# Reordering of the vector-engine program in the merge phase: the early-tile residual and mix split, and the closing routing rounds

A Trainium2 kernel in raw Bass, reviewed for correctness before it was run.

## The reference

~~~python
import math
import jax, jax.numpy as jnp
from jax import lax
import numpy as np
D_MODEL = 1024
BATCH = 1
SEQ = 256
DEPTH = 1
DEC_BATCH = 1
DEC_SEQ = 1024
PAST_LEN = 128
A_HEADS = 8
A_HEAD_DIM = 64
A_WIDTH = A_HEADS * A_HEAD_DIM
A_CONV = 5
A_CHUNK = 64
B_GROUPS = ((128, 1), (512, 4), (2048, 16))
B_HEADS_PER_GROUP = 4
B_HEADS = B_HEADS_PER_GROUP * len(B_GROUPS)
B_HEAD_DIM = 64
B_WIDTH = B_HEADS * B_HEAD_DIM
B_OUT_WIDTH = B_HEADS_PER_GROUP * B_HEAD_DIM
B_BLOCK = 64
N_EXPERTS = 16
D_EXPERT = 1024
CAPACITY_FACTOR = 2
EPS = 1e-6
NEG = -1e30
SPLIT_POINTS = (3 * A_WIDTH,
                4 * A_WIDTH,
                4 * A_WIDTH + 2 * A_HEADS,
                4 * A_WIDTH + 4 * A_HEADS,
                4 * A_WIDTH + 4 * A_HEADS + 3 * B_WIDTH)
IN_WIDTH = 4 * A_WIDTH + 4 * A_HEADS + 3 * B_WIDTH + 2 * D_MODEL
kernel_name = "hybrid_deltanet_dilated_attn_ec_moe_encoder"
def rmsnorm(x, g):
    xf = x.astype(jnp.float32)
    y = xf * lax.rsqrt(jnp.mean(xf * xf, axis=-1, keepdims=True) + EPS)
    return (y * g.astype(jnp.float32)).astype(x.dtype)
def l2norm(x):
    xf = x.astype(jnp.float32)
    return xf * lax.rsqrt(jnp.sum(xf * xf, axis=-1, keepdims=True) + EPS)
def alibi_slopes():
    return jnp.asarray(2.0 ** (-8.0 * np.arange(1, B_HEADS + 1) / B_HEADS), dtype=jnp.float32)
def centred_depthwise_conv(x, w):
    c = x.shape[-1]
    pad = (A_CONV - 1) // 2
    return lax.conv_general_dilated(x, w.astype(x.dtype)[:, None, :], window_strides=(1,),
                                    padding=[(pad, pad)], dimension_numbers=('NWC', 'WIO', 'NWC'),
                                    feature_group_count=c)
def gated_delta_chunked(q, k, v, g, beta):
    bn, s, h, dk = q.shape
    dv = v.shape[-1]
    n = s // A_CHUNK
    f32 = jnp.float32
    def to_chunks(t):
        return t.astype(f32).reshape(bn, n, A_CHUNK, h, -1).transpose(1, 0, 3, 2, 4)
    qc = to_chunks(q) * (dk ** -0.5)
    kc, vc = to_chunks(k), to_chunks(v)
    gc = g.astype(f32).reshape(bn, n, A_CHUNK, h).transpose(1, 0, 3, 2)
    bc = beta.astype(f32).reshape(bn, n, A_CHUNK, h).transpose(1, 0, 3, 2)
    gcum = jnp.cumsum(gc, axis=-1)
    idx = jnp.arange(A_CHUNK)
    causal = idx[:, None] >= idx[None, :]
    strict = idx[:, None] > idx[None, :]
    decay = jnp.where(causal, jnp.exp(jnp.minimum(gcum[..., :, None] - gcum[..., None, :], 0.0)), 0.0)
    kb = kc * bc[..., None]
    lower = jnp.where(strict, jnp.einsum('nbhcd,nbhed->nbhce', kb, kc) * decay, 0.0)
    tmat = lower + jnp.eye(A_CHUNK, dtype=f32)
    rhs = jnp.concatenate([vc * bc[..., None], kb * jnp.exp(gcum)[..., None]], axis=-1)
    sol = lax.linalg.triangular_solve(tmat, rhs, left_side=True, lower=True, unit_diagonal=True)
    u, w = sol[..., :dv], sol[..., dv:]
    attn_intra = jnp.where(causal, jnp.einsum('nbhcd,nbhed->nbhce', qc, kc) * decay, 0.0)
    def step(state, inp):
        q_i, k_i, u_i, w_i, a_i, g_i = inp
        v_new = u_i - jnp.einsum('bhcd,bhdv->bhcv', w_i, state)
        o = (jnp.einsum('bhcd,bhdv->bhcv', q_i * jnp.exp(g_i)[..., None], state)
             + jnp.einsum('bhce,bhev->bhcv', a_i, v_new))
        g_last = g_i[..., -1]
        state = (state * jnp.exp(g_last)[..., None, None]
                 + jnp.einsum('bhcd,bhcv->bhdv', k_i * jnp.exp(g_last[..., None] - g_i)[..., None], v_new))
        return state, o
    state0 = jnp.zeros((bn, h, dk, dv), f32)
    _, o = lax.scan(step, state0, (qc, kc, u, w, attn_intra, gcum))
    return o.transpose(1, 0, 3, 2, 4).reshape(bn, s, h, dv)
def dilated_window_attention(q, k, v, window, dilation, slopes):
    bn, s, h, dh = q.shape
    side = window // (2 * dilation)
    length = s // dilation
    nb = -(-length // B_BLOCK)
    lp = nb * B_BLOCK
    bd = bn * dilation
    def to_phases(t):
        t = t.astype(jnp.float32).reshape(bn, length, dilation, h, dh).transpose(0, 2, 1, 3, 4)
        return jnp.pad(t.reshape(bd, length, h, dh), ((0, 0), (0, lp - length), (0, 0), (0, 0)))
    def neighbours(t):
        tb = jnp.pad(t, ((0, 0), (B_BLOCK, B_BLOCK), (0, 0), (0, 0))).reshape(bd, nb + 2, B_BLOCK, h, dh)
        return jnp.concatenate([tb[:, :-2], tb[:, 1:-1], tb[:, 2:]], axis=2)
    qb = to_phases(q).reshape(bd, nb, B_BLOCK, h, dh)
    kb = neighbours(to_phases(k))
    vb = neighbours(to_phases(v))
    qpos = jnp.arange(nb)[:, None] * B_BLOCK + jnp.arange(B_BLOCK)[None, :]
    kpos = (jnp.arange(nb)[:, None] - 1) * B_BLOCK + jnp.arange(3 * B_BLOCK)[None, :]
    delta = kpos[:, None, :] - qpos[:, :, None]
    valid = (jnp.abs(delta) <= side) & (kpos[:, None, :] >= 0) & (kpos[:, None, :] < length)
    dist = (jnp.abs(delta) * dilation).astype(jnp.float32)
    scores = (jnp.einsum('bnqhd,bnkhd->bhnqk', qb, kb) * (dh ** -0.5)
              - slopes[:, None, None, None] * dist)
    scores = jnp.where(valid, scores, NEG)
    lse = jax.nn.logsumexp(scores, axis=-1)
    p = jnp.exp(scores - lse[..., None])
    o = jnp.einsum('bhnqk,bnkhd->bnqhd', p, vb).reshape(bd, lp, h, dh)[:, :length]
    lse = lse.transpose(0, 2, 3, 1).reshape(bd, lp, h)[:, :length]
    o = o.reshape(bn, dilation, length, h, dh).transpose(0, 2, 1, 3, 4).reshape(bn, s, h, dh)
    lse = lse.reshape(bn, dilation, length, h).transpose(0, 2, 1, 3).reshape(bn, s, h)
    return o, lse
def token_mixer(hn, w_in, conv_w, a_log, dt_bias, a_norm, w_proj_a, w_proj_b, w_out):
    bn, s, _ = hn.shape
    dt = hn.dtype
    proj = jnp.einsum('bsd,dc->bsc', hn, w_in)
    qkv_a, z, beta_raw, alpha_raw, qkv_b, gates = jnp.split(proj, SPLIT_POINTS, axis=-1)
    qkv_a = jax.nn.silu(centred_depthwise_conv(qkv_a, conv_w))
    qa, ka, va = [t.reshape(bn, s, A_HEADS, A_HEAD_DIM) for t in jnp.split(qkv_a, 3, axis=-1)]
    qa, ka = l2norm(qa), l2norm(ka)
    beta = jax.nn.sigmoid(beta_raw.astype(jnp.float32)).reshape(bn, s, 2, A_HEADS)
    g = (-jnp.exp(a_log.astype(jnp.float32))
         * jax.nn.softplus(alpha_raw.astype(jnp.float32).reshape(bn, s, 2, A_HEADS) + dt_bias.astype(jnp.float32)))
    o_fwd = gated_delta_chunked(qa, ka, va, g[:, :, 0], beta[:, :, 0])
    flip = lambda t: jnp.flip(t, axis=1)
    o_bwd = flip(gated_delta_chunked(flip(qa), flip(ka), flip(va), flip(g[:, :, 1]), flip(beta[:, :, 1])))
    oa = rmsnorm(o_fwd + o_bwd, a_norm) * jax.nn.silu(z.astype(jnp.float32).reshape(bn, s, A_HEADS, A_HEAD_DIM))
    ya = jnp.einsum('bsc,cd->bsd', oa.reshape(bn, s, A_WIDTH).astype(dt), w_proj_a)
    qb, kb, vb = [t.reshape(bn, s, B_HEADS, B_HEAD_DIM) for t in jnp.split(qkv_b, 3, axis=-1)]
    slopes = alibi_slopes()
    outs, lses = [], []
    for gi, (window, dilation) in enumerate(B_GROUPS):
        hs = slice(gi * B_HEADS_PER_GROUP, (gi + 1) * B_HEADS_PER_GROUP)
        o_g, lse_g = dilated_window_attention(qb[:, :, hs], kb[:, :, hs], vb[:, :, hs], window, dilation, slopes[hs])
        outs.append(o_g)
        lses.append(lse_g)
    weights = jax.nn.softmax(jnp.stack(lses, axis=0), axis=0)
    ob = jnp.sum(weights[..., None] * jnp.stack(outs, axis=0), axis=0)
    yb = jnp.einsum('bsc,cd->bsd', ob.reshape(bn, s, B_OUT_WIDTH).astype(dt), w_proj_b)
    gate_a, gate_b = jnp.split(jax.nn.sigmoid(gates), 2, axis=-1)
    return jnp.einsum('bsd,de->bse', gate_a * ya + gate_b * yb, w_out)
def expert_choice_ffn(hn, w_router, w_gate, w_up, w_down):
    bn, s, d = hn.shape
    t = bn * s
    cap = (CAPACITY_FACTOR * t) // N_EXPERTS
    xt = hn.reshape(t, d)
    aff = jax.nn.softmax(jnp.einsum('td,de->te', xt, w_router).astype(jnp.float32), axis=-1)
    gate, idx = lax.top_k(aff.T, cap)
    xe = xt[idx]
    hdn = jax.nn.silu(jnp.einsum('ecd,edf->ecf', xe, w_gate)) * jnp.einsum('ecd,edf->ecf', xe, w_up)
    ye = jnp.einsum('ecf,efd->ecd', hdn, w_down) * gate[..., None].astype(hn.dtype)
    y = jnp.zeros_like(xt).at[idx.reshape(-1)].add(ye.reshape(-1, d))
    return y.reshape(bn, s, d)
def run_trunk(x, norm_mix, w_in, conv_w, a_log, dt_bias, a_norm, w_proj_a, w_proj_b, w_out,
              norm_ffn, w_router, w_gate, w_up, w_down, norm_final):
    for l in range(DEPTH):
        x = x + token_mixer(rmsnorm(x, norm_mix[l]), w_in[l], conv_w[l], a_log[l], dt_bias[l], a_norm[l],
                            w_proj_a[l], w_proj_b[l], w_out[l])
        x = x + expert_choice_ffn(rmsnorm(x, norm_ffn[l]), w_router[l], w_gate[l], w_up[l], w_down[l])
    return rmsnorm(x, norm_final)
def setup_inputs(seed: int = 0) -> dict:
    key = jax.random.key(seed)
    ks = jax.random.split(key, 20)
    f32 = jnp.float32
    nrm = lambda k, shape, scale: jax.random.normal(k, shape, f32) * scale
    dt0 = jnp.exp(jax.random.uniform(ks[6], (DEPTH, 2, A_HEADS), f32, math.log(1e-3), math.log(1e-1)))
    return {
        "x_prompt": nrm(ks[0], (BATCH, SEQ, D_MODEL), 1.0),
        "x_sample": nrm(ks[1], (DEC_BATCH, DEC_SEQ, D_MODEL), 1.0),
        "norm_mix": 1.0 + nrm(ks[2], (DEPTH, D_MODEL), 0.02),
        "w_in": nrm(ks[3], (DEPTH, D_MODEL, IN_WIDTH), D_MODEL ** -0.5),
        "conv_w": nrm(ks[4], (DEPTH, A_CONV, 3 * A_WIDTH), A_CONV ** -0.5),
        "a_log": jnp.log(jax.random.uniform(ks[5], (DEPTH, 2, A_HEADS), f32, 1.0, 16.0)),
        "dt_bias": dt0 + jnp.log(-jnp.expm1(-dt0)),
        "a_norm": 1.0 + nrm(ks[7], (DEPTH, A_HEAD_DIM), 0.02),
        "w_proj_a": nrm(ks[8], (DEPTH, A_WIDTH, D_MODEL), A_WIDTH ** -0.5),
        "w_proj_b": nrm(ks[9], (DEPTH, B_OUT_WIDTH, D_MODEL), B_OUT_WIDTH ** -0.5),
        "w_out": nrm(ks[10], (DEPTH, D_MODEL, D_MODEL), D_MODEL ** -0.5),
        "norm_ffn": 1.0 + nrm(ks[11], (DEPTH, D_MODEL), 0.02),
        "w_router": nrm(ks[12], (DEPTH, D_MODEL, N_EXPERTS), D_MODEL ** -0.5),
        "w_gate": nrm(ks[13], (DEPTH, N_EXPERTS, D_MODEL, D_EXPERT), D_MODEL ** -0.5),
        "w_up": nrm(ks[14], (DEPTH, N_EXPERTS, D_MODEL, D_EXPERT), D_MODEL ** -0.5),
        "w_down": nrm(ks[15], (DEPTH, N_EXPERTS, D_EXPERT, D_MODEL), D_EXPERT ** -0.5),
        "norm_final": 1.0 + nrm(ks[16], (D_MODEL,), 0.02),
    }
def reference(x_prompt, x_sample, norm_mix, w_in, conv_w, a_log, dt_bias, a_norm, w_proj_a, w_proj_b,
              w_out, norm_ffn, w_router, w_gate, w_up, w_down, norm_final):
    y_prompt = run_trunk(x_prompt, norm_mix, w_in, conv_w, a_log, dt_bias, a_norm, w_proj_a, w_proj_b, w_out,
                         norm_ffn, w_router, w_gate, w_up, w_down, norm_final)
    y_sample = run_trunk(x_sample, norm_mix, w_in, conv_w, a_log, dt_bias, a_norm, w_proj_a, w_proj_b, w_out,
                         norm_ffn, w_router, w_gate, w_up, w_down, norm_final)
    return (y_prompt, y_sample)
_drawn_inputs = setup_inputs
def setup_inputs(seed=0):
    import zlib
    import numpy as np
    out = dict(_drawn_inputs(seed))
    spreads = {}
    factors = {'norm_mix': 2.969, 'a_norm': 4.656, 'norm_ffn': 3.375, 'norm_final': 2.861}
    for name, (base, spread) in spreads.items():
        noise = np.random.default_rng([zlib.crc32(name.encode()), seed]).standard_normal(out[name].shape)
        drawn = base * np.exp(spread * noise) if base else spread * noise
        out[name] = __import__('jax').numpy.asarray(drawn.astype(out[name].dtype))
    for name, factor in factors.items():
        out[name] = (out[name] * factor).astype(out[name].dtype)
    return out
~~~

## The kernel before

This version passed the check below.

Parts that the change does not touch are left out, as marked.

~~~python
from contextlib import ExitStack, contextmanager
from dataclasses import dataclass
import numpy as np
import concourse.bass as bass
from concourse import mybir
ALU = mybir.AluOpType
ACT = mybir.ActivationFunctionType
F32 = mybir.dt.float32
U32 = mybir.dt.uint32
AX = mybir.AxisListType
P = 128
D = 1024
KT = D // P
TS, TP = 1024, 256
T = TS + TP
NT = T // P
CHUNKS = ((0, 512), (512, 512), (1024, 256))
CONV = 5
RAW = T + 6
EPS = 1e-6
A_TILES = 12
TOK_COLS = 3360
TOK_BLOCK = 336
TOK_BLOCKS = TOK_COLS // TOK_BLOCK
@contextmanager
def signals(nc):
    held = []
    def signal(name):
        held.append(nc.alloc_semaphore(name))
# ... lines 30 to 33 left out
HEADS, HD = 8, 64
CH = 64
STEPS = T // CH
S_STEPS = TS // CH
# ... lines 38 to 63 left out
LN_AND_EXP = "natural_log_exp_and_others"
CHUNK_TILES = 4
def channel_weights(nc, ctx):
    sb = lambda n, d: ctx.enter_context(nc.sbuf_tensor(n, [P, 2, KT, P], d))
    sem = nc.alloc_semaphore
    return ChannelWeights(sb("ch_w", F32), sb("ch_w_rounded", F32R), sb("ch_w_rest", F32R), [sem(f"ch_w_ready{b}") for b in range(2)], sem("ch_w_rounded"), sem("ch_w_split"),
                          ctx.enter_context(nc.psum_tensor("ch_wide", [P, 2, 2, 512], F32)), sem("ch_proj_done"))
# ... lines 71 to 74 left out
def phase_norm(nc, io, nT, nT_lo, ident, weights, spare):
    with ExitStack() as ctx:
        sb = lambda n, s, d=F32: ctx.enter_context(nc.sbuf_tensor(n, s, d))
        ps = lambda n, s: ctx.enter_context(nc.psum_tensor(n, s, F32))
        sem = ctx.enter_context(signals(nc))
        SPARE_TILES = 3
# ... lines 81 to 89 left out
        GROUPED = [(0,), (1,), *((t, t + 1) for t in range(2, NT, 2))]
# ... lines 91 to 205 left out
CH_TILES = 24
GAP = T + 2
PAD = 64
QK_COLS = PAD + TS + PAD + TP + PAD
GROUPS = (1, 4, 16)
def phase_channels(nc, io, dr, nT, nT_lo, ident, weights, tokens):
    with ExitStack() as ctx:
        sb = lambda n, s, d=F32: ctx.enter_context(nc.sbuf_tensor(n, s, d))
        ps = lambda n, s: ctx.enter_context(nc.psum_tensor(n, s, F32))
# ... lines 215 to 248 left out
        KN_STORES = 4
# ... lines 250 to 471 left out
GH = 4
WIN = 2 * P
OUT_W = GH * HD + 2 * GH
V_ROWS = QK_COLS
UNIT_HEADS = [2 * (s % 2) + s // 2 for s in range(GH)]
LOADED_AHEAD = 3
UNITS = 3 * NT
MIXER_AT = (4, 5, 6)
BEGUN_AT = (7, 8)
ORDER = (*range(TS // P, NT), *range(TS // P))
V_RING = 5
V_BLOCKS = NT + 2
# ... lines 484 to 493 left out
def phase_attention(nc, io, dr, ident, spare, begun, load_mixer_first):
    with ExitStack() as ctx:
        sb = lambda n, s, d=F32: ctx.enter_context(nc.sbuf_tensor(n, s, d))
        ps = lambda n, s: ctx.enter_context(nc.psum_tensor(n, s, F32))
# ... lines 498 to 546 left out
        FIRST_TABLES = [bias_of(ORDER[0], g) for g in range(3)]
        OTHER_TABLES = []
# ... lines 549 to 731 left out
BIASES = 8
PICKED = ((0, 0), (1, 0), (TS // P - 1, 0), (0, 1), (1, 1), (0, 2), (TS // P, 1), (TS // P, 2))
SLOPES = [float(x) for x in (2.0 ** (-8.0 * np.arange(1, 13) / 12)).astype(np.float32)]
# ... lines 735 to 749 left out
BLK = 32
FAR = (slice(0, BLK), slice(P - BLK, P))
NEAR = (slice(BLK, 2 * BLK), slice(2 * BLK, 3 * BLK))
NH = HEADS
# ... lines 754 to 757 left out
BETA_AT, ALPHA_AT, V_AT, Z_AT, GATE_AT = 0, 16, 32, 800, 1312
COLS = 5 * HEADS
GROUP_COUNT = TOK_BLOCKS * NT
VALUES_BEFORE = 3
def step_at(s):
    return 21 + 15 * s // 4
class TokenWeights:
    def __init__(self, nc, ctx):
        sb = lambda n, s, d=F32: ctx.enter_context(nc.sbuf_tensor(n, s, d))
# ... lines 767 to 770 left out
        self.loaded = nc.alloc_semaphore("tk_w_ready")
        self.rounded_done = nc.alloc_semaphore("tk_w_first_rounded")
        self.split_done = nc.alloc_semaphore("tk_w_first_split")
        self.rows_stored = nc.alloc_semaphore("ch_rows_stored")
def phase_tokens(nc, io, dr, nT, nT_lo, ident, tokens):
    with ExitStack() as ctx:
        sb = lambda n, s, d=F32: ctx.enter_context(nc.sbuf_tensor(n, s, d))
        ps = lambda n, s: ctx.enter_context(nc.psum_tensor(n, s, F32))
        sem = ctx.enter_context(signals(nc))
        BANKS = 4
        PARTS = 4
# ... lines 782 to 791 left out
        DCOLS_AT = 4 * NT * 2 * HEADS
        PACKED_AT = DCOLS_AT + NT * 2 * COLS
        TRI_AT = PACKED_AT + NT * 32
# ... lines 795 to 848 left out
        LAQ_STORES = 5
        SLOTS_N = range(GROUP_COUNT + 4)
# ... lines 851 to 1190 left out
BATCH = 4
TOKEN_BATCHES = 3
BATCH_STRIDE = 5
LATE_GROUPS = STEPS // BATCH - TOKEN_BATCHES
BLOCK = BLK * BLK
TERMS = (BLK // 2) * (BLK // 2)
PART_ROWS = (0, 8, 15, 22, BLK - 1)
# ... lines 1198 to 1250 left out
RING = 4
# ... lines 1252 to 1259 left out
LOADED_EARLY = 2
LOADS = 10
DELTA_SHAPES = dict(at=[P, NH, CH], kq=[P, NH, 2 * CH], off=[P, NH, BLK], x0=[P, NH, BLK], x1=[P, NH, BLK], kv=[P, 2, NH, HD])
# ... lines 1263 to 1282 left out
class EarlyLoads:
# ... lines 1284 to 1293 left out
    CONSTANTS = 16 * 4
# ... lines 1295 to 1304 left out
def early_loads(nc, ctx):
    sb = lambda n, shape: ctx.enter_context(nc.sbuf_tensor(n, shape, F32))
# ... lines 1307 to 1309 left out
    return EarlyLoads(**of, cols=cols, spread=spread, const_in=nc.alloc_semaphore("dl_const_in"), loaded=[nc.alloc_semaphore(f"dl_loaded{b}") for b in range(LOADED_EARLY)])
AHEAD_STEPS = RING - 1
MIXER_STEPS = (4, 7, 10, 13)
FIRST_TILE_STEP = STEPS - 3
def phase_delta(nc, io, dr, ident, begun, load_mixer, first_tile):
    with ExitStack() as ctx:
        sb = lambda n, s, d=F32: ctx.enter_context(nc.sbuf_tensor(n, s, d))
        ps = lambda n, s: ctx.enter_context(nc.psum_tensor(n, s, F32))
# ... lines 1318 to 1569 left out
EXPERTS = 16
CAP_S, CAP_P = 2 * TS // EXPERTS, 2 * TP // EXPERTS
SLOTS = CAP_S + CAP_P
HALF = 512
MIXER_WEIGHTS = len(MIXER_AT) + len(MIXER_STEPS)
def next_place(nc):
    return -(-nc.sbuf_base // 32) * 32
def shared_weights(nc, ctx, io):
    held_at = next_place(nc)
    held = ctx.enter_context(nc.sbuf_tensor("weights", [P, HELD, KT, PIECE], F32))
    wide = [held[:, n:n + 2].rearrange("p s k c -> p (s k c)").rearrange("p (k c) -> p k c", c=D) for n in range(0, HELD, 2)]
    mixer = wide[0], wide[1][:, 0:2], wide[2:]
    mixer_ready = nc.alloc_semaphore("mixer_weights_ready")
    mixer_rest_ready = nc.alloc_semaphore("mixer_rest_ready")
    w_loaded = [nc.alloc_semaphore(f"expert_weights_{n}_loaded") for n in range(HELD)]
# ... lines 1585 to 1596 left out
GANG = 4
GANGS = EXPERTS // GANG
QUARTERS = P // CAP_P
QUARTER = D // QUARTERS
class FirstTile:
    def __init__(self, nc, ctx, held):
        sb = lambda n, s: ctx.enter_context(nc.sbuf_tensor(n, s, F32))
# ... lines 1604 to 1617 left out
        self.loaded, self.eps_set, self.summed, self.squared, self.mean, self.dm, self.silu, self.ln, self.rstd, self.exp, self.gate_done, self.on_done, self.weighted_done = (
            nc.alloc_semaphore(f"ft_{n}") for n in names)
    LOADS = 6
# ... lines 1621 to 1685 left out
LAST = 5
ROUNDS = CAP_S // 8
PROMPT_ROUNDS = CAP_P // 8
LOW_TILES = 5
LOW_W, HIGH_W = LOW_TILES * P, TS - LOW_TILES * P
ROWS_H, ROWS_P = slice(0, EXPERTS), slice(32, 32 + EXPERTS)
LOW_AT_ONCE = {9: (0, 0, 1, 2), 10: (1, 1, 2, 3)}
LAST_SAMPLE = TS // P - 1
class Routing:
    def __init__(self, nc, ctx):
        sb = lambda n, s, d=F32: ctx.enter_context(nc.sbuf_tensor(n, s, d))
# ... lines 1697 to 1701 left out
def phase_merge(nc, io, dr, ident, weights, weights_ready, rest_ready, load_rest, load_ahead, first_tile, routing, held_at):
    with ExitStack() as ctx:
        sb = lambda n, s, d=F32: ctx.enter_context(nc.sbuf_tensor(n, s, d))
        ps = lambda n, s: ctx.enter_context(nc.psum_tensor(n, s, F32))
# ... lines 1706 to 1758 left out
        S = {n: sem(f"mg_{n}") for n in (
# ... lines 1760 to 1766 left out
        hn_stored = [sem(f"mg_hn_stored{b}") for b in range(2)]
        def has(tile):
            return 0 <= tile < NT
        with nc.Block() as block:
            @block.sync
            def _(sp):
# ... lines 1773 to 1788 left out
                for c in range(NT + LAST):
                    if c >= 1 and has(c + 1):
                        load(c + 1)
                    if c == 1:
                        for dst, src in ((fgain[:], io["norm_ffn"].partition_broadcast(P)), (wr[:], io["w_router"].rearrange("(k p) c -> p k c", p=P))):
                            sp.dma_start(dst, src).then_inc(S["const"], 16)
                    if has(c - 4):
                        t = c - 4
                        r = slice(t * P, t * P + P)
# ... lines 1798 to 1800 left out
                        sp.dma_start(dr["hn"][r, :], hn[:, t % 2]).then_inc(hn_stored[t % 2], 16)
                    if has(c - 1):
                        t = c - 1
                        if t >= 2:
# ... lines 1805 to 1816 left out
            def _(pool):
# ... lines 1818 to 1849 left out
                def add_residual(t):
                    b = t % 2
                    pool.wait_ge(x_loaded[b], 16 * (t // 2 + 1))
                    for h in range(2):
                        cols = slice(h * 512, h * 512 + 512)
                        pool.wait_ge(S["out_copied"], 2 * (t - BY_POOL) + h + 1)
                        pool.tensor_tensor(x2[:, b, cols], x2[:, b, cols], xin[:, b, cols], ALU.add).then_inc(S["x2"], 1)
                add_gated(BY_POOL)
                for t in range(BY_POOL, NT):
                    if t + 1 < NT:
                        add_gated(t + 1)
                    add_residual(t)
            @block.tensor
            def _(pe):
# ... lines 1864 to 1894 left out
                def project_out(t, h, ks=range(KT)):
                    cols = slice(h * 512, h * 512 + 512)
                    if h == 0:
                        pe.wait_ge(S["mix_t"], t + 1)
                    if t <= BY_POOL:
                        pe.wait_ge(S["x2"], 2 * (t - 1) + h + 1)
                    else:
                        pe.wait_ge(S["out_copied"], 2 * (t - 1 - BY_POOL) + h + 1)
                    if t == 1:
                        pe.wait_ge(S["wo_rounded"], KT)
# ... lines 1905 to 1965 left out
                for c in range(4, NT + LAST):
                    if has(c - 2):
                        project_in(c - 2, 0)
                    if has(c - 3) and c != NT + 2:
                        turn_mix(c - 3)
                    if has(c - 2):
                        project_in(c - 2, 1)
                    if 0 <= c - 5 < LAST_SAMPLE:
                        turn_affinities(c - 5)
                    if c - 4 == LAST_SAMPLE:
# ... lines 1976 to 1983 left out
                        continue
                    if has(c - 3):
                        project_out(c - 3, 0)
                    if c == NT + 3:
                        pe.wait_ge(S["gb"], 2 * NT)
                        wait_busy(BUSY_NORMED)
                    if has(c - 4):
                        turn_normed(c - 4)
                    if c == NT + 3:
                        wait_busy(BUSY_COPY)
                    if has(c - 1):
                        turn_in(c - 1)
                    if has(c - 3):
                        project_out(c - 3, 1)
                    if has(c - 4):
                        if 0 <= c - 5 < TS // P:
                            pe.wait_ge(S["aff_taken"], c - 4)
# ... lines 2001 to 2021 left out
            def _(act):
# ... lines 2023 to 2052 left out
                for c in range(1, NT + LAST):
                    if has(c - 4):
                        t, b = c - 4, c % 2
                        if t >= BY_POOL:
                            copy_out(t)
                        act.wait_ge(S["x2"], 2 * (t + 1))
# ... lines 2059 to 2065 left out
                        act.activation(st[b][:, 66:67], st[b][:, 65:66], ACT.Exp, scale=-0.5).then_inc(S["rstd_x"], 1)
                    if has(c - 5) and c != last_sample:
                        exponentials(c - 5)
                    if has(c - 3) and 3 < c != last_sample:
                        mix_out(c - 3)
                    if has(c) and c >= 1:
                        b = c % 2
                        act.wait_ge(inputs[b], 64 * (c // 2 + 1))
# ... lines 2074 to 2090 left out
                    if c == 1:
                        open_gates(1)
                        act.preload_act_table_set(LN_AND_EXP)
                    if has(c - 4):
                        act.wait_ge(S["hn_turned"], c - 3)
                        act.copy(hn_t[:], wide_turned[:]).then_inc(S["hn_t"], 1)
                    if c == last_sample - 1:
                        exponentials(c - 4)
                        mix_out(c - 2)
                    if has(c - 1) and c >= 2:
                        turned_out(c - 1)
                    if c == 2:
# ... lines 2103 to 2105 left out
            def _(dve):
# ... lines 2107 to 2111 left out
                def gated(t, h):
                    b, cols, n = t % 2, slice(h * 512, h * 512 + 512), 2 * t + h + 1
                    if h == 0 and t == 0:
                        dve.wait_ge(first_tile.gate_done, 1)
                    elif h == 0:
                        dve.wait_ge(S["sig"], t + 1)
                        if t >= 2:
                            dve.wait_ge(S["out_done"], 2 * (t - 1))
                    dve.wait_ge(S["y_done"], 2 * n - 1)
                    dve.tensor_tensor(mix[:, b, cols], y[:, 0, :], gate(t)[:, cols], ALU.mult).then_inc(S["ga"], 1)
                    dve.wait_ge(S["y_done"], 2 * n)
                    gate_b = gate(t)[:, D + h * 512:D + h * 512 + 512]
                    dve.tensor_tensor(gate_b, y[:, 1, :], gate_b, ALU.mult).then_inc(S["gb"], 1)
                    if t >= BY_POOL:
                        return
                    dve.wait_ge(S["ga"], n)
                    dve.wait_ge(S["gb"], n)
                    one("mixed", n, dve.tensor_tensor(mix[:, b, cols], mix[:, b, cols], gate_b, ALU.add))
                def split_mix(t):
                    dve.wait_ge(S["mix_t"], t + 1)
                    rest(dve, mix_rest(t), wide_turned[:], mix_rounded(t)).then_inc(S["mix_rest"], 1)
                def split_output(k):
                    dve.wait_ge(S["wo_rounded"], k + 1)
                    dve.wait_ge(S["wo_used"], k + 1)
                    rest(dve, wo_rest(k), wo_whole(k), wo_rounded[:, k]).then_inc(S["wo_rest_dve"], 1)
                def statistics(t):
                    b = t % 2
                    s = lambda lo, n: st[b][:, lo:lo + n]
                    dve.wait_ge(S["sq"], t + 1)
                    dve.tensor_reduce(s(8, 8), od[:, b, 0].rearrange("p (h c) -> p h c", h=HEADS), AX.X, ALU.add).then_inc(S["sumsq"], 1)
                    dve.wait_ge(inputs[b], 64 * (t // 2 + 1))
                    m = att[:, b, :, GH * HD:GH * HD + GH]
                    one("m1", t + 1, dve.tensor_tensor(s(28, 4), m[:, 0, :], m[:, 1, :], ALU.max))
                    one("m2", t + 1, dve.tensor_tensor(s(28, 4), s(28, 4), m[:, 2, :], ALU.max))
                    e = s(16, 12).rearrange("p (g h) -> p g h", g=3)
                    dve.tensor_tensor(e, m, s(28, 4).unsqueeze(1).to_broadcast([P, 3, GH]), ALU.subtract).then_inc(S["dm"], 1)
                def weighted(t):
                    b = t % 2
                    s = lambda lo, n: st[b][:, lo:lo + n]
                    den = att[:, b, :, GH * HD + GH:OUT_W]
                    e = s(16, 12).rearrange("p (g h) -> p g h", g=3)
                    ed = s(32, 12).rearrange("p (g h) -> p g h", g=3)
                    dve.wait_ge(S["eatt"], t + 1)
                    one("ed", t + 1, dve.tensor_tensor(ed, e, den, ALU.mult))
                    one("den", t + 1, dve.tensor_reduce(s(44, 4), ed.rearrange("p g h -> p h g"), AX.X, ALU.add))
                    one("rden", t + 1, dve.reciprocal(s(44, 4), s(44, 4)))
                    one("wgt", t + 1, dve.tensor_tensor(ed, e, s(44, 4).unsqueeze(1).to_broadcast([P, 3, GH]), ALU.mult))
                    for g in range(3):
                        heads = att[:, b, g, 0:GH * HD].rearrange("p (h c) -> p h c", h=GH)
                        last = dve.tensor_tensor(heads, heads, s(32 + GH * g, GH).unsqueeze(2).to_broadcast([P, GH, HD]), ALU.mult)
                    one("wv", t + 1, last)
                    if t >= 2:
                        dve.wait_ge(S["on_turned"], t - 1)
                    one("ob_done", t + 1, dve.tensor_reduce(ob[b][:], att[:, b, :, 0:GH * HD].rearrange("p g c -> p c g"), AX.X, ALU.add))
                def residual(t, h):
                    b, cols = t % 2, slice(h * 512, h * 512 + 512)
                    if h == 0:
                        dve.wait_ge(x_loaded[b], 16 * (t // 2 + 1))
                        if t >= 2:
                            dve.wait_ge(S["hn"], t - 1)
                            dve.wait_ge(x2_stored[b], 16 * (t // 2))
                    if t == 0:
                        dve.wait_ge(S["wo_used"], KT)
                    else:
                        dve.wait_ge(S["out_done"], 2 * t + h + 1)
                    dve.tensor_tensor(x2[:, b, cols], out[:, h, :], xin[:, b, cols], ALU.add).then_inc(S["x2"], 1)
                def normed(t):
                    b = t % 2
                    dve.wait_ge(S["rstd_x"], t + 1)
                    if t == 0:
                        dve.wait_ge(S["const"], 32)
                    if t >= 2:
                        dve.wait_ge(S["hn_turned"], t - 1)
                        dve.wait_ge(hn_stored[b], 16 * (t // 2))
                    dve.scalar_tensor_tensor(out=hn[:, b], in0=x2[:, b], scalar=st[b][:, 66:67], in1=fgain[:], op0=ALU.mult, op1=ALU.mult).then_inc(S["hn"], 1)
                def highest(t):
                    o = t % 2
                    dve.wait_ge(S["logits"], t + 1)
                    one("lmax", t + 1, dve.tensor_reduce(st[o][:, 68:69], logit, AX.X, ALU.max))
                    dve.tensor_scalar(st[o][:, 69:70], st[o][:, 68:69], -1.0, None, ALU.mult).then_inc(S["lneg"], 1)
                def affinities(t):
                    o = t % 2
                    dve.wait_ge(S["lexp"], t + 1)
                    one("lrec", t + 1, dve.reciprocal(st[o][:, 71:72], st[o][:, 70:71]))
                    dve.tensor_scalar(aff[:, t, :], st[o][:, 72:88], st[o][:, 71:72], None, ALU.mult).then_inc(S["aff"], 1)
                def take_affinities(t):
                    dve.wait_ge(S["aff_turned"], t + 1)
                    if t < LOW_TILES:
                        dst, src = low_aff[:, t * P:(t + 1) * P], aff_turned[ROWS_H, :]
                    elif t < TS // P:
                        dst, src = high_aff[ROWS_H, (t - LOW_TILES) * P:(t - LOW_TILES + 1) * P], aff_turned[ROWS_H, :]
                    else:
                        dst, src = high_aff[ROWS_P, (t - TS // P) * P:(t - TS // P + 1) * P], aff_turned[ROWS_P, :]
                    if t == LOW_TILES:
                        dve.wait_ge(S["filled"], 1)
                    one("aff_taken", t + 1, dve.tensor_copy(dst, src))
                low_rounds, high_rounds = [0], [0]
                def low_best(count):
                    for r in range(low_rounds[0], low_rounds[0] + count):
                        cols = slice(8 * r, 8 * r + 8)
                        one("low_ranked", 2 * r + 1, dve.max(out=low_val[:, cols], in_=low_aff[:]))
                        found = dve.max_index(out=low_idx[:, cols], in_max=low_val[:, cols], in_values=low_aff[:])
                        if r < ROUNDS - 1:
                            one("low_ranked", 2 * r + 2, dve.match_replace(out=low_aff[:], in_to_replace=low_val[:, cols], in_values=low_aff[:], imm_value=-1.0))
                        else:
                            found.then_inc(S["low_ranked"], 1)
                            dve.wait_ge(S["low_ranked"], 2 * r + 2)
                    low_rounds[0] += count
                def high_best(count):
                    for r in range(high_rounds[0], high_rounds[0] + count):
                        rows = ROWS_H if r < ROUNDS - PROMPT_ROUNDS else slice(0, ROWS_P.stop)
                        cols = slice(8 * r, 8 * r + 8)
                        one("ranked", 2 * r + 1, dve.max(out=high_val[rows, cols], in_=high_aff[rows]))
                        found = dve.max_index(out=high_idx[rows, cols], in_max=high_val[rows, cols], in_values=high_aff[rows])
                        if r < ROUNDS - 1:
                            one("ranked", 2 * r + 2, dve.match_replace(out=high_aff[rows], in_to_replace=high_val[rows, cols], in_values=high_aff[rows], imm_value=-1.0))
                        else:
                            found.then_inc(S["ranked"], 1)
                            dve.wait_ge(S["ranked"], 2 * r + 2)
                    high_rounds[0] += count
                gated(0, 0)
                gated(0, 1)
                for c in range(1, NT + 1):
                    low_n, low_a, low_b, low_c = LOW_AT_ONCE.get(c, (0, 0, 0, 0))
                    if has(c - 5):
                        highest(c - 5)
                    low_best(low_n)
                    if has(c - 4):
                        normed(c - 4)
                    if has(c - 5):
                        affinities(c - 5)
                    if has(c - 2) and c > 2 and c != 4:
                        gated(c - 2, 0)
                    if c == 3:
                        split_output(DVE_SPLITS[0])
                    if has(c):
                        statistics(c)
                    if has(c - 3) and c > 3:
                        split_mix(c - 3)
                    low_best(low_a)
                    if has(c - 2) and c > 2:
                        gated(c - 2, 1)
                    if c == 3:
                        split_output(DVE_SPLITS[1])
                        gated(2, 0)
                    if has(c - 5):
                        take_affinities(c - 5)
                    low_best(low_b)
                    if has(c):
                        weighted(c)
                    if has(c - 3) and c - 3 < BY_POOL:
                        residual(c - 3, 0)
                    low_best(low_c)
                    if has(c - 3) and c - 3 < BY_POOL:
                        residual(c - 3, 1)
                highest(LAST_SAMPLE - 1)
                low_best(1)
                normed(LAST_SAMPLE)
                affinities(LAST_SAMPLE - 1)
                gated(NT - 1, 0)
                split_mix(NT - 2)
                low_best(1)
                gated(NT - 1, 1)
                take_affinities(LAST_SAMPLE - 1)
                low_best(2)
                highest(LAST_SAMPLE)
                affinities(LAST_SAMPLE)
                low_best(1)
                take_affinities(LAST_SAMPLE)
                split_mix(NT - 1)
                high_best(4)
                normed(NT - 2)
                high_best(2)
                low_best(ROUNDS - low_rounds[0])
                high_best(5)
                highest(NT - 2)
                normed(NT - 1)
                affinities(NT - 2)
                high_best(1)
                take_affinities(NT - 2)
                highest(NT - 1)
                affinities(NT - 1)
                dve.wait_ge(S["low_ranked"], 2 * ROUNDS)
                dve.tensor_copy(low_at[:], low_idx[:]).then_inc(S["merge"], 1)
                dve.wait_ge(S["merge"], 1)
                dve.tensor_scalar(low_at[:], low_at[:], float(LOW_W), None, ALU.subtract).then_inc(S["merge"], 1)
                high_best(ROUNDS - PROMPT_ROUNDS - high_rounds[0])
                take_affinities(NT - 1)
                high_best(PROMPT_ROUNDS)
                merges = [2]
                def merge_step(ins):
                    merges[0] += 1
                    one("merge", merges[0], ins)
                opposite = high_val[ROWS_H, ::-1]
                dve.tensor_copy(high_at[:], high_idx[ROWS_H, ::-1])
                dve.tensor_copy(prompt_at[:], high_idx[ROWS_P, CAP_S - CAP_P:])
                dve.tensor_copy(prompt_val[:], high_val[ROWS_P, CAP_S - CAP_P:]).then_inc(S["prompt_listed"], 1)
                merge_step(dve.tensor_tensor(from_low[:], low_val[:], opposite, ALU.is_ge))
                dve.tensor_scalar(prompt_at[:], prompt_at[:], float(TS), None, ALU.add).then_inc(S["prompt_listed"], 1)
                merge_step(dve.tensor_tensor(low_at[:], low_at[:], high_at[:], ALU.subtract))
                merge_step(dve.tensor_tensor(low_at[:], low_at[:], from_low[:], ALU.mult))
                dve.tensor_tensor(best[:], low_val[:], opposite, ALU.max)
                merge_step(dve.scalar_tensor_tensor(out=low_at[:], in0=low_at[:], scalar=float(LOW_W), in1=high_at[:], op0=ALU.add, op1=ALU.add))
                dve.wait_ge(S["prompt_listed"], 2)
                for q in range(QUARTERS):
                    dve.tensor_scalar(quarter_at[:, q], prompt_at[:], float(QUARTERS), float(q), ALU.mult, ALU.add).then_inc(S["quartered"], 1)
                dve.wait_ge(S["listed"], 1)
                dve.tensor_copy(routing.gang_idx[:], prompt_listed[:, 48:48 + GANGS])
                dve.wait_ge(S["listed"], 2)
                dve.tensor_copy(routing.sample_idx[:], listed[:, 0:16])
                dve.tensor_copy(routing.gain_s[:], listed[:, 16:32])
                dve.tensor_copy(routing.gain_p[:], prompt_listed[:, 64:80])
                dve.wait_ge(S["listed"], 3)
                dve.tensor_copy(routing.quarter_idx[:], quarter_listed[:, 0:16])
MERGE_STEPS = 6
POOL_SPLITS = {2: (0, 1), 3: (2, 3), 4: (4, 5)}
DVE_SPLITS = (6, 7)
BY_POOL = NT - 3
BUSY_NORMED, BUSY_COPY, BUSY_TURNED, BUSY_RANKS, BUSY_GATHER, BUSY_ROUNDED = 16, 4, 4, 16, 12, 8
DE = 1024
FT = DE // P
PIECE = 2 * P
NP = 3 * KT // 2
WIDE = 1024
HALVES = 2
HALF_TILES = FT // HALVES
HELD = 8
SPLIT = 5
AHEAD = 3
PLACES = 10
LAST_E = EXPERTS - 1
FINAL_SLOTS = NT // 2
FINAL_FIRST = 2
FINAL_SQUARES = {6: (0, 1), 7: (2, 3), 10: (4, 5), 11: (6, 7, 8, 9)}
def phase_experts(nc, io, dr, ident, held, w_loaded, routing, y):
    with ExitStack() as ctx:
        sb = lambda n, s, d=F32: ctx.enter_context(nc.sbuf_tensor(n, s, d))
        ps = lambda n, s: ctx.enter_context(nc.psum_tensor(n, s, F32))
        sem = ctx.enter_context(signals(nc))
        more = sb("ex_weights", [P, PLACES - HELD, KT, PIECE])
        w_hi = sb("ex_w_rounded", [P, SPLIT, 2, WIDE], F32R)
        w_lo = sb("ex_w_rest", [P, SPLIT, 2, WIDE], F32R)
        sample_idx, gang_idx, quarter_idx, gain_s, gain_p = (routing.sample_idx, routing.gang_idx, routing.quarter_idx, routing.gain_s, routing.gain_p)
        xs = sb("ex_xs", [CAP_S, D])
        xp = sb("ex_xp", [GANG * CAP_P, D])
        xpt = sb("ex_xpt", [P, 2, KT, GANG * CAP_P])
        xt = sb("ex_xt", [P, KT, 2, CAP_S], F32R)
        sg = sb("ex_sg", [P, HALF_TILES, P])
        sgp = sb("ex_sgp", [P, P])
        h = sb("ex_h", [P, HALF_TILES, P])
        hp = sb("ex_hp", [P, P])
        ht = sb("ex_ht", [P, FT, 2, CAP_S], F32R)
        hpt = sb("ex_hpt", [P, FT, CAP_P])
        ys = sb("ex_ys", [CAP_S, D])
        yp = sb("ex_yp", [P, QUARTER])
        fold = sb("fn_fold", [P, CAP_P])
        quarter_gain = sb("fn_quarter_gain", [P, QUARTER])
        ss = sb("fn_ss", [P, 3, NT + 2])
        fgain, squares = xp, xs
        xall = held[:, FINAL_FIRST:FINAL_FIRST + FINAL_SLOTS].rearrange("p s k c -> p (s k c)").rearrange("p (t c) -> p t c", c=D)
        s_acc = ps("ex_s_acc", [P, HALVES, 2, 512])
        y_acc = ps("ex_y_acc", [P, 2, 512])
        p_acc = ps("ex_p_acc", [P, HALVES, 2, P])
        yp_acc = ps("ex_yp_acc", [P, 2, QUARTER])
        flat = lambda t: t.rearrange("p b c -> p (b c)")
        hidden = lambda f, side: flat(s_acc[:, f]).rearrange("p (t s c) -> p t s c", s=2, c=P)[:, :, side]
        x_turned_to = s_acc[:, 0]
        turned_to = lambda f: flat(y_acc) if f == 0 else flat(s_acc[:, 1])
        place = lambda i: held[:, i % PLACES] if i % PLACES < HELD else more[:, i % PLACES - HELD]
        raw = lambda i: place(i).rearrange("p k c -> p (k c)").rearrange("p (k c) -> p k c", k=2)
        at = lambda e, n: NP * e + n
        quarters = lambda t: t.rearrange("t (q c) -> (t q) c", q=QUARTERS)
        gathered, prompt_gathered, scattered = sem("ex_gathered"), sem("ex_prompt_gathered"), sem("ex_scattered")
        w_rounded, w_split = sem("ex_w_rounded_done"), sem("ex_w_split")
        w_in = [*w_loaded, *(sem(f"ex_w_in{n}") for n in range(HELD, PLACES))]
        used, s_done = sem("ex_used"), sem("ex_s_done")
        x_turned, xt_hi, xt_lo = sem("ex_x_turned"), sem("ex_xt_hi"), sem("ex_xt_lo")
        xp_turned, xpt_low, xpt_high = sem("ex_xp_turned"), sem("ex_xpt_low"), sem("ex_xpt_high")
        silu_s, silu_p, h_s, h_p = sem("ex_silu_s"), sem("ex_silu_p"), sem("ex_h_s"), sem("ex_h_p")
        h_turned, hp_turned = sem("ex_h_turned"), sem("ex_hp_turned")
        ht_hi, ht_lo, hpt_out = sem("ex_ht_hi"), sem("ex_ht_lo"), sem("ex_hpt_out")
        y_out = sem("ex_y_out")
        fn_loaded = [sem(f"fn_loaded{k}") for k in range(FINAL_SLOTS)]
        fn_gain_in, fn_folded = sem("fn_gain_in"), sem("fn_folded")
        fn_sumsq, fn_mean, fn_inverse, fn_rstd = sem("fn_sumsq"), sem("fn_mean"), sem("fn_inverse"), sem("fn_rstd")
        fn_scaled, fn_stored = sem("fn_scaled"), sem("fn_stored")
        base_gathered = sem("fn_base_gathered")
        ys_added, yp_added, ys_squared, yp_squared, yp_summed = (sem(f"fn_{n}") for n in ("ys_added", "yp_added", "ys_squared", "yp_squared", "yp_summed"))
        rows_mean, rows_inverse, rows_rstd, rows_scaled = (sem(f"fn_rows_{n}") for n in ("mean", "inverse", "rstd", "scaled"))
        rows_stored = sem("fn_rows_stored")
        H = NT // FINAL_SLOTS
        def opens(e):
            return e % GANG == GANG - 1 and e + 1 < EXPERTS
        with nc.Block() as block:
            @block.sync
            def _(sp):
                for i in range(HELD, NP * EXPERTS):
                    if i >= PLACES:
                        sp.wait_ge(used, i - PLACES + 1)
                    sp.dma_start(place(i), io["w_expert"][i // NP, i % NP]).then_inc(w_in[i % PLACES], 16)
                sp.wait_ge(xp_turned, GANGS)
                sp.dma_start(fgain[:], io["norm_final"].partition_broadcast(P)).then_inc(fn_gain_in, 16)
                for q in range(QUARTERS):
                    sp.dma_start(quarter_gain[q * CAP_P:(q + 1) * CAP_P], io["norm_final"][:, q * QUARTER:(q + 1) * QUARTER].partition_broadcast(CAP_P)).then_inc(fn_gain_in, 16)
                sp.wait_ge(scattered, 32 * LAST_E)
                for k in range(FINAL_SLOTS):
                    sp.wait_ge(used, NP * EXPERTS - PLACES + k + 1)
                    sp.dma_start(xall[:, 2 * k:2 * k + 2, :], dr["x2"][2 * k * P:2 * (k + 1) * P].rearrange("(t p) c -> p t c", p=P)).then_inc(fn_loaded[k], 16)
                for t in range(NT):
                    sp.wait_ge(fn_scaled, t + 1)
                    sp.dma_start(y[t * P:(t + 1) * P, :], xall[:, t, :]).then_inc(fn_stored, 16)
                sp.wait_ge(fn_stored, 16 * NT)
            @block.gpsimd
            def _(pool):
                def gather(e):
                    if e >= 1:
# ... lines 2428 to 2724 left out
def layer(nc, io, y):
    dram = lambda n, s, d=F32: nc.dram_tensor(n, s, d, kind="Internal").ap()
# ... lines 2727 to 2734 left out
    with nc.sbuf_tensor("identity", [P, P], F32) as ident:
        with nc.sbuf_tensor("normed", [P, KT, T], F32R) as normed, nc.sbuf_tensor("normed_rest", [P, KT, T], F32R) as normed_lo:
# ... lines 2737 to 2786 left out
def kernel(**inputs):
# ... lines 2788 to 2791 left out
    io = {n[3:]: nc.dram_tensor(n, a.shape, mybir.dt.from_np(a.dtype), kind="ExternalInput").ap() for n, a in arrays.items()}
    y = nc.dram_tensor("y", [T, D], F32, kind="ExternalOutput").ap()
# ... lines 2794 to 2797 left out
~~~

## The change

The change reorders work on the vector engine so that other engines get their inputs sooner and gaps are filled. At trip 3 the residual of tile 0 now comes before the gating of tile 2, and the mix split of tile 1 moves up from trip 4, so ScalarE and TensorE can start the next steps earlier. Near the end, the ranking rounds of the upper sample half are redistributed. The last tile's logit maximum is issued before the previous tile's affinities are copied out, so that copy overlaps the exponentials on ScalarE.

~~~diff
--- before.py
+++ after.py
@@ -2245,25 +2245,28 @@
                     if c == 3:
                         split_output(DVE_SPLITS[0])
                     if has(c):
                         statistics(c)
-                    if has(c - 3) and c > 3:
+                    if has(c - 3) and c > 4:
                         split_mix(c - 3)
                     low_best(low_a)
                     if has(c - 2) and c > 2:
                         gated(c - 2, 1)
                     if c == 3:
                         split_output(DVE_SPLITS[1])
+                        residual(0, 0)
+                        residual(0, 1)
                         gated(2, 0)
+                        split_mix(1)
                     if has(c - 5):
                         take_affinities(c - 5)
                     low_best(low_b)
                     if has(c):
                         weighted(c)
-                    if has(c - 3) and c - 3 < BY_POOL:
+                    if has(c - 3) and 0 < c - 3 < BY_POOL:
                         residual(c - 3, 0)
                     low_best(low_c)
-                    if has(c - 3) and c - 3 < BY_POOL:
+                    if has(c - 3) and 0 < c - 3 < BY_POOL:
                         residual(c - 3, 1)
                 highest(LAST_SAMPLE - 1)
                 low_best(1)
                 normed(LAST_SAMPLE)
@@ -2282,15 +2285,15 @@
                 high_best(4)
                 normed(NT - 2)
                 high_best(2)
                 low_best(ROUNDS - low_rounds[0])
-                high_best(5)
+                high_best(3)
                 highest(NT - 2)
                 normed(NT - 1)
                 affinities(NT - 2)
-                high_best(1)
+                high_best(2)
+                highest(NT - 1)
                 take_affinities(NT - 2)
-                highest(NT - 1)
                 affinities(NT - 1)
                 dve.wait_ge(S["low_ranked"], 2 * ROUNDS)
                 dve.tensor_copy(low_at[:], low_idx[:]).then_inc(S["merge"], 1)
                 dve.wait_ge(S["merge"], 1)
~~~

## The check

The check is the build for the chip, then a run in the instruction-level simulator with its race detector on. The run must end, and the outputs must be finite and agree with the reference within bounds. The ways it can end:

A. it passes
B. a data race: two accesses to the same memory (SBUF, PSUM or DRAM) that nothing orders, a PSUM bank conflict among them
C. a semaphore race: a wait that different increments can meet, or an increment or clear that is not ordered with a wait and can change what the wait sees
D. deadlock or hang: instructions wait on each other for ever, whether the build finds the cycle, the simulator stops, or the run times out
E. NaN or inf turns up in an output or on the way
F. wrong values: finite, but they differ from the reference by more than the check allows
G. a read of memory that was never written or still holds another tile's data, or an access out of bounds
H. the build refuses the kernel: no space, an operand or instruction that the hardware rules do not allow, or a check of the builder such as low-precision accumulation
I. the chip stops the program with an error

## The review, before the run

**Trip 3, `residual(0, ·)` moved up.** It waits on `x_loaded[0]` and `S["wo_used"] >= KT`. The preceding `split_output(DVE_SPLITS[1])` handles k = 7 and already waits for `wo_used >= 8 = KT`, so no new TensorE wait appears. TensorE runs tile 0's output projection before its loop starts at c = 4, so it cannot depend on `gated(2, 0)`. Safe.

**Trip 3, `split_mix(1)` moved up.**
- It needs `mix_t >= 2`, which ScalarE's `mix_out(1)` provides at c = 4, after `act.wait_ge(S["x2"], 2)`. Both residuals of tile 0 now precede it, so that wait is met. Without that move this would be a cycle.
- `mix_out(1)` also needs `turn_mix(1)`, which follows `project_in(2, 0)`. `gated(1, 1)` comes earlier on VectorE.
- `weighted(3)` now follows the split. The old order already ran `gated(2, 0)` before `weighted(3)`, and that needs `project_in(2, 0)` and so `turned_out(2)`. ScalarE's trip 3 therefore does not need `weighted(3)`.
- The buffer of `mix_rest(1)` is free of `turn_mix(1)` through the `mix_t` wait.

**Coverage.** Splits run for tile 1 (moved), 2..7 at c = 5..10, then 8 and 9. Residuals run for tile 0 (moved) and 1..6 at c = 4..9. Increments of `x2` and `mix_rest` keep their number and order.

**Ranking counts.** The old sum was 4+2+5+1 = 12 and the new one is 4+2+3+2 = 11. `high_best(ROUNDS - PROMPT_ROUNDS - high_rounds[0])` now runs 16-4-11 = 1 round, still before `take_affinities(NT - 1)`. All 12 touch `ROWS_H` only, so `high_aff[ROWS_P]` is not disturbed. Safe.

**Scratch columns.** `highest(9)` writes `st[1]` columns 68–69; `affinities(8)` uses `st[0]`. The previous user of the `st[1]` columns was tile 7, which is finished. `lneg` and `lexp` counts stay in order.

**Least trusted: `highest(NT - 1)` now before `take_affinities(NT - 2)`.** TensorE guards the logits of tile c-4 with `if 0 <= c - 5 < TS // P: pe.wait_ge(S["aff_taken"], c - 4)`.
- A router matmul has no byte-level reason to wait for the copy out of `aff_turned`. The natural reason is that `logit` and `aff_turned` share a PSUM bank. By shape, `y`, `out` and `wide_turned` take two banks each, and the six transposed input tiles would take about one and a half more, so the two small areas would sit together.
- With NT = 10, `has(c - 4)` stops at c = 13. The clause `< TS // P` therefore excludes exactly c = 13, the logits of tile 9. That fits an order in which the transpose of tile 8's affinities is issued after `logits(9)`; a wait there would hang.

In the old order `take_affinities(8)` waited for `aff_turned >= 9` before `highest(9)` read `logit`. TensorE's transpose into the bank was therefore over before VectorE, and ScalarE through `lneg`, read the same bank.

In the new order `highest(9)` waits only for `logits >= 10`. TensorE has `aff(8)` long before, because two ranking rounds lie between. It may write `aff_turned[ROWS_P]` (partitions 32–47) while the reduction reads `logit` on all partitions, quadrant 1 included. The exponentials of tile 9 on ScalarE have the same exposure. The Trainium skill's PSUM page says that two engines on one bank and quadrant at once collide even at disjoint columns. No semaphore shown orders the pair now.

The allocation and the tail of the TensorE program are not shown. With separate banks the new order passes. If TensorE transposes tile 8 first and waits for `aff_taken` before the last logits, the new order hangs.

Numerics do not change: the operations are the same and every value is used as before.

A 36, B 50, C 2, D 8, E 0.5, F 1.5, G 1, H 0.5, I 0.5

Forecast: B.

## The result

The version failed with a data race.

~~~text
PsumBankConflict: PSUM bank conflict (core 0): DVE READ(mg_in_turned) and the earlier PE WRITE(mg_in_turned) both use PSUM bank 7, partitions 32-63, and nothing orders them: the earlier instruction is PE instruction #8427 and engine DVE is only synchronized with PE instructions through #8426. Two engines may not access one 2048-byte PSUM bank within the same 32-partition quadrant at the same time, reads included and whether or not their bytes overlap (here partitions 32-47 on PE and 0-127 on DVE): the bank is one single-ported RAM per partition and the hardware does not arbitrate. On trn2 the NEFF runs to completion and NRT reports TRAINIUM_NC_ERROR_TYPE_PSUM_COLLISION (NRT_EXEC_COMPLETED_WITH_ERR, code 1004), a colliding read can return corrupted data and a colliding Activation or DVE write is mostly dropped; measured for every pairing of a PE write, an Activation read or write and a DVE read or write in one block, clean across quadrants and across banks. Order the two with a semaphore wait, or put them on different banks. (neuron-cc's scheduler fences such pairs, in a pass concourse does not run; Tile serializes the accesses to each PSUM bank.)
Prior Instruction I-13222 :  PE Matmult wait:S[mg_aff_taken]>=8 out=[dt.float32@mg_in_turned_set+33664:[[1024, 16], [1, 128]]] in=[dt.float32@identity_set:[[128, 128], [1, 128]], dt.float32@mg_aff_set+128:[[160, 128], [1, 16]]] start_tensor_calc=True stop_tensor_calc=True tile_size=(128, 32) tile_position=(0, 32)  update:S[mg_aff_turned]++1
Current Instruction I-14289 : DVE TensorReduce wait:S[mg_logits]>=10 out=[dt.float32@mg_st_set+68:[[128, 128], [1, 1]]] in=[dt.float32@mg_in_turned_set+768:[[1024, 128], [1, 16]]] op=AluOpType.max axis=AxisListType.X  update:S[mg_lmax]++1
~~~

## The repair

A later version passed the same check. Against the failing version:

~~~diff
--- before.py
+++ after.py
@@ -2285,20 +2285,20 @@
                 high_best(4)
                 normed(NT - 2)
                 high_best(2)
                 low_best(ROUNDS - low_rounds[0])
                 high_best(3)
                 highest(NT - 2)
                 normed(NT - 1)
                 affinities(NT - 2)
                 high_best(2)
+                take_affinities(NT - 2)
                 highest(NT - 1)
-                take_affinities(NT - 2)
                 affinities(NT - 1)
                 dve.wait_ge(S["low_ranked"], 2 * ROUNDS)
                 dve.tensor_copy(low_at[:], low_idx[:]).then_inc(S["merge"], 1)
                 dve.wait_ge(S["merge"], 1)
                 dve.tensor_scalar(low_at[:], low_at[:], float(LOW_W), None, ALU.subtract).then_inc(S["merge"], 1)
                 high_best(ROUNDS - PROMPT_ROUNDS - high_rounds[0])
                 take_affinities(NT - 1)
                 high_best(PROMPT_ROUNDS)
                 merges = [2]
~~~

## Why

**The fault** is the swap near the end of the vector-engine program:

```
high_best(2)
highest(NT - 1)
take_affinities(NT - 2)
```

NT is 10, so `highest(9)` now runs before `take_affinities(8)`.

**The shared bank.** The tool gives both addresses in `mg_in_turned`, whose rows hold 1024 fp32 elements.
- The VectorE read starts at offset 768: columns 768–783 on partitions 0–127. It waits for `S[mg_logits]>=10`, so it is `highest(9)` reading `logit`.
- The TensorE write starts at offset 33664 = 32 × 1024 + 896: columns 896–1023 on partitions 32–47. Its input begins at `mg_aff_set+128` = 8 × 16, so it turns tile 8's affinities into `aff_turned[ROWS_P]`.

A bank holds 512 fp32 columns, so both fall in the second bank of that tensor, which the tool calls bank 7. The reduction covers every quadrant, so they also share the quadrant of partitions 32–63. The bytes are disjoint, but the rule is per bank and quadrant.

**The missing order.** VectorE is synchronized with TensorE only through instruction #8426, and the transpose is #8427. The tenth `logits` increment therefore does not cover the transpose, which is issued after it. The transpose itself waits for `aff_taken` to reach 8, which `take_affinities(7)` supplied long before. Tile 8's affinities are also written before `high_best(2)`. So nothing makes the transpose wait for `highest(9)`, nor the other way round.

In the passing version `take_affinities(8)` stood first. Its line `dve.wait_ge(S["aff_turned"], t + 1)` waits for 9, and the transpose posts `mg_aff_turned`. VectorE could not reach `highest(9)` until #8427 had finished. The wait needed to copy the data also served as the fence for the next read of that bank.

The place of that wait in VectorE's program, ahead of `highest(9)`, was the whole protection at this point. The guard `if 0 <= c - 5 < TS // P:` leaves out c = 13, where c - 5 = 8, so that line does not make TensorE wait for tile 8 to be taken on that trip.

**The repair** moves `take_affinities(NT - 2)` back above `highest(NT - 1)`. The wait for `aff_turned` at 9 again precedes the read, so this is a real ordering and not a way round the checker. Tile 9's affinities are turned only after `affinities(9)` has produced them, later in VectorE's program. The price is the overlap that the swap was meant to gain.

**What is unrelated.** The repaired version keeps `high_best(3)` and `high_best(2)`, and keeps every change at trip 3: the earlier `residual(0, 0)`, `residual(0, 1)` and `split_mix(1)`, and the new conditions on c. It passes, so none of these caused the failure.

**What is not settled.** The report shows that an order is missing, not that the two accesses overlapped in time. ScalarE's exponentials of tile 9, whose code is not shown, presumably follow `lneg` from `highest(9)` and may have had the same exposure; the run reported only the VectorE pair.

## On a chip

The tool message and the Trainium skill's PSUM page both say that a TensorE write and a VectorE read of one bank and quadrant at the same time raise a collision even at disjoint columns: the run ends with status 1004 and the read can return wrong data. Harm on a chip is therefore possible whenever the transpose and the reduction overlap; how often they would is not shown.

## The review in hindsight

The review named the right pair, bank hazard and missing order. The deciding step was: "In the old order `take_affinities(8)` waited for `aff_turned >= 9` before `highest(9)` read `logit`." It asked what the moved wait had protected beyond its own copy. It also read the bound `< TS // P` as a sign that tile 8's transpose follows the logits of tile 9 on TensorE. The tool's #8426 and #8427 agree.

The shared bank was inferred from sizes and marked as such; columns 768 and 896 of one tensor confirm it.

One argument concerns timing: "TensorE has `aff(8)` long before, because two ranking rounds lie between." The transpose stands behind the logits of tile 9 on TensorE, so an early input does not let it run ahead of them; it means that the transpose can run directly behind them, which is also when `highest(9)` is released if VectorE is already waiting. Whether the two meet in time is not shown. What counts is that no semaphore puts the transpose before or after the read, which the review states separately.

A supporting sign went unused. Through the rest of the vector-engine program each `take_affinities(t)` comes before `highest(t + 1)`, and the changed lines are the only break in that pattern.

## What to carry to other kernels

When a wait moves later in an engine's program, list everything after its old place that relied on it, not only the instruction it stands next to. In PSUM that list goes by bank and 32-partition quadrant: a read of other columns in the same bank still needs the other engine's write to be ordered before or after it. A count posted by a matmul covers that matmul and the matmuls before it, not those after it (a count from a nop or a DMA does not cover earlier work in this way), so look at what the other engine issues next into the same bank. A pairing that holds for every other tile and breaks for one deserves a check.
